# A change to a kernel

A Trainium2 kernel in raw Bass for eight cores. Each change is traced through the code before it is run; then its result is given, and at the end why.

## The inputs

From the reference program:

~~~python
D_MODEL = 1024
BATCH = 8
SEQ = 4096
DEPTH = 1
CHUNK = 64
Q_BLOCK = 128
N_MEM = 256
HEAD_DIM = 64
A_HEADS = 4
A_QK_DIM = HEAD_DIM
A_V_DIM = 2 * HEAD_DIM
B_HEADS = 8
B_DIM = HEAD_DIM
B_LEFT_CHUNKS = 8
B_BAND = B_LEFT_CHUNKS + 1
REL_CLIP = 128
C_HEADS = 4
C_DIM = 128
D_FF = 2816
ROPE_THETA = 10000.0
EPS = 1e-6
NEG = -1e30
N_BRANCH = 3
A_Q = A_HEADS * 2 * A_QK_DIM
A_V = A_HEADS * A_V_DIM
B_W = B_HEADS * B_DIM
C_W = C_HEADS * C_DIM
BRANCH_W = 512
IN_COLS = 2 * A_Q + A_V + 3 * B_W + C_W
def setup_inputs(seed: int = 0) -> dict:
    key = jax.random.key(seed)
    ks = iter(jax.random.split(key, 40))
    L, D, F = DEPTH, D_MODEL, D_FF
    def w(shape, fan_in):
        return jax.random.normal(next(ks), shape, jnp.float32) * (fan_in ** -0.5)
    def gain(shape):
        return 1.0 + 0.01 * jax.random.normal(next(ks), shape, jnp.float32)
    def small(shape, s):
        return s * jax.random.normal(next(ks), shape, jnp.float32)
    return {
        "x": jax.random.normal(next(ks), (BATCH, SEQ, D), jnp.float32),
        "mem": jax.random.normal(next(ks), (BATCH, N_MEM, D), jnp.float32),
        "ffn1_norm": gain((L, D)),
        "ffn1_wg": w((L, D, F), D),
        "ffn1_wu": w((L, D, F), D),
        "ffn1_wd": w((L, F, D), F),
        "mix_norm": gain((L, D)),
        "w_in": w((L, D, IN_COLS), D),
        "a_q_norm": gain((L, A_QK_DIM)),
        "a_k_norm": gain((L, A_QK_DIM)),
        "a_lambda": small((L, 4, A_QK_DIM), 0.1),
        "a_sub_norm": gain((L, A_V_DIM)),
        "b_q_norm": gain((L, B_DIM)),
        "b_k_norm": gain((L, B_DIM)),
        "b_rel_bias": small((L, B_HEADS, 2 * REL_CLIP + 1), 0.1),
        "mem_norm": gain((L, D)),
        "w_mem_kv": w((L, D, 2 * C_W), D),
        "c_q_norm": gain((L, C_DIM)),
        "c_k_norm": gain((L, C_DIM)),
        "w_gate": w((L, D, N_BRANCH * D), D),
        "b_gate": small((L, N_BRANCH * D), 0.01),
        "w_branch": w((L, N_BRANCH, BRANCH_W, D), BRANCH_W),
        "w_out": w((L, D, D), D),
        "ffn2_norm": gain((L, D)),
        "ffn2_wg": w((L, D, F), D),
        "ffn2_wu": w((L, D, F), D),
        "ffn2_wd": w((L, F, D), F),
        "final_norm": gain((L, D)),
    }
~~~

## The kernel

This version passes the check below. Parts that the changes do not touch are left out, as marked.

~~~python
import math
from contextlib import ExitStack
import numpy as np
import concourse.bass as bass
import concourse.mybir as mybir
from concourse.bass_utils import run_bass_kernel_spmd
F32 = mybir.dt.float32
BF16 = mybir.dt.bfloat16
AF = mybir.ActivationFunctionType
ALU = mybir.AluOpType
AX = mybir.AxisListType.X
D = 1024
SEQ = 4096
NMEM = 256
DFF = 2816
NFC = DFF // 128
T = 512
EPS = 1e-6
NSLOT = 4
SLOTW = 4096
LA = 6
LAMBDA_INIT = 0.8 - 0.6 * math.exp(-0.3 * 0)
# ... lines 23 to 29 stand in the diff
NEG = -30000.0
SM_NEGLAM, SM_GSUB, SM_EPS, SM_ONE = 0, 1, 2, 8
CSCALE = 128.0 ** -0.5
def _fm(w, c0, cw=128):
    k = w.shape[0]
    nk = k // 128
    return np.ascontiguousarray(
        w[:, c0:c0 + cw].reshape(nk, 128, cw).transpose(1, 0, 2).reshape(128, nk * cw))
def build_units():
    units = []
    units.append(("mk", 4096))
    units.append(("mv", 4096))
    for f in (1, 2):
        for i in range(11):
            units.append((f"ffn{f}_up{i}", 4096))
        for dc in range(8):
            units.append((f"ffn{f}_dn{dc}", NFC * 128))
        if f == 1:
            for nm in ("ak", "av", "aq", "bk", "bv", "bq", "cq"):
                units.append((f"in_{nm}", 4096))
# ... lines 50 to 57 left out
    for nm, w in units:
# ... lines 59 to 61 left out
UNITS, UOFF, WALLW = build_units()
def build_wall(inp):
# ... lines 64 to 95 left out
    for nm, w in UNITS:
        o, _ = UOFF[nm]
        assert parts[nm].shape == (128, w), (nm, parts[nm].shape, w)
        wall[:, o:o + w] = parts[nm]
    return wall
def build_pvec(inp):
    pv = np.zeros((128, NPV), np.float32)
    def colmajor(v):
        return v.reshape(8, 128).T
    pv[:, PV_FFN1:PV_FFN1 + 8] = colmajor(inp["ffn1_norm"][0])
    pv[:, PV_MIX:PV_MIX + 8] = colmajor(inp["mix_norm"][0])
    pv[:, PV_FFN2:PV_FFN2 + 8] = colmajor(inp["ffn2_norm"][0])
    pv[:, PV_FIN:PV_FIN + 8] = colmajor(inp["final_norm"][0])
    pv[:, PV_MEMN:PV_MEMN + 8] = colmajor(inp["mem_norm"][0])
    bg = inp["b_gate"][0]
    for dc in range(8):
        for n in range(3):
            pv[:, PV_BG + dc * 3 + n] = bg[n * 1024 + dc * 128: n * 1024 + dc * 128 + 128]
    p = np.arange(128)
    pv[:, PV_AQ] = inp["a_q_norm"][0][p % 64]
    pv[:, PV_AK] = inp["a_k_norm"][0][p % 64]
    pv[:, PV_ASUB] = inp["a_sub_norm"][0]
    pv[:, PV_BQ] = inp["b_q_norm"][0][p % 64]
# ... lines 119 to 124 stand in the diff
    cm = np.zeros((128, NCM, 128), np.float32)
    cm[:, CM_INV1024] = 1.0 / 1024
    for b in range(2):
        cm[b * 64:(b + 1) * 64, CM_BD64, b * 64:(b + 1) * 64] = 1.0 / 64
    cm[:, CM_C128] = 1.0 / 128
    cm[:, CM_ONES] = 1.0
    cm[:, CM_IDENT] = np.eye(128, dtype=np.float32)
# ... lines 132 to 138 left out
    cm[:, CM_MASKA] = np.where((k // 64) > (q // 64), NEG, 0.0)
    cm[:, CM_ONESL, 0:64] = 1.0
    cm[:, CM_ONESR, 64:128] = 1.0
    cm[0:64, CM_SEL0, :] = 1.0 / 64
    cm[64:128, CM_SEL1, :] = 1.0 / 64
# ... lines 144 to 157 left out
class Dry:
    def then_inc(self, sem, value=1):
        return self
    def wait_ge(self, sem, value):
        return self
    def matmul(self, *a, **k):
        return self
    def activation(self, *a, **k):
        return self
    def copy(self, *a, **k):
        return self
    def mul(self, *a, **k):
        return self
    def tensor_tensor(self, *a, **k):
        return self
    def scalar_tensor_tensor(self, *a, **k):
        return self
# ... lines 175 to 180 stand in the diff
    def memset(self, *a, **k):
        return self
    def dma_start(self, *a, **k):
        return self
class Waits:
    def __init__(self, e):
        self.e = e
        self.seen = {}
    def wait_ge(self, name, sem, value):
        if value > self.seen.get(name, 0):
            self.seen[name] = value
            self.e.wait_ge(sem, value)
class Values:
# ... lines 194 to 207 left out
    def sig(self, name, *key):
        n = self.count[name] = self.count.get(name, 0) + 1
        assert self.dry or self.value[(name, *key)] == n
        self.value[(name, *key)] = n
        return self._sem(name), 1
# ... lines 213 to 217 left out
    def at(self, name, *key):
        return name, self._sem(name), (self.value.get((name, *key), 1) if self.dry else self.value[(name, *key)])
    def vacant(self, key, bank):
        n = self.tenants[bank]
        assert self.dry or self.bank[key] == (bank, n)
        self.bank[key] = (bank, n)
        self.tenants[bank] += 1
        return f"free{bank}", self._sem(f"free{bank}"), n
    def filled(self, key):
        return self.sig(f"full{self.bank[key][0]}", key)
    def full(self, key):
        return self.at(f"full{self.bank[key][0]}", key)
    def release(self, key):
        return self._sem(f"free{self.bank[key][0]}"), 1
    def released(self, key):
        b, n = self.bank.get(key, (0, 0))
        return f"free{b}", self._sem(f"free{b}"), n + 1
class Rotation:
# ... lines 236 to 241 left out
    def take(self):
        b = self.banks[self.n % len(self.banks)]
        self.n += 1
        return b
JOBS = [(nm, i) for nm in ("ak", "av", "aq", "bk", "bv", "bq", "cq") for i in range(4)]
ROPED = ("ak", "aq")
TOKEN_MAJOR = ("av", "bv")
FM = [i for i, (nm, _) in enumerate(JOBS) if nm not in TOKEN_MAJOR]
RP = [i for i, (nm, _) in enumerate(JOBS) if nm in ROPED]
JOB = {j: i for i, j in enumerate(JOBS)}
JOB_CM = {"ak": CM_BD64, "aq": CM_BD64, "bk": CM_BD64, "bq": CM_BD64, "cq": CM_C128}
JOB_PV = {"ak": PV_AK, "aq": PV_AQ, "bk": PV_BK, "bq": PV_BQ, "cq": PV_CQ}
def build_program(S=SEQ, debug=False):
    NT = S // T
    NKB = S // 128
# ... lines 257 to 261 left out
    cmat_d = nc.dram_tensor("cmat", [128, NCM * 128], F32, kind="ExternalInput").ap()
    cos_d = nc.dram_tensor("cosT", [128, S], F32, kind="ExternalInput").ap()
    sin_d = nc.dram_tensor("sinT", [128, S], F32, kind="ExternalInput").ap()
    btab_d = nc.dram_tensor("btab", [128, 8, 640], F32, kind="ExternalInput").ap()
    outT = nc.dram_tensor("outT", [D, S], F32, kind="ExternalOutput").ap()
    scr = nc.dram_tensor("scr", [128, WALLW], BF16, kind="Internal").ap()
    es = ExitStack()
# ... lines 269 to 275 stand in the diff
    hT = sb("hT", [128, 8, T], BF16)
    U = sb("U", [128, 24, T], BF16)
    wring = sb("wring", [128, NSLOT, SLOTW], BF16)
    cos_sb = sb("cos_sb", [128, T], F32)
    sin_sb = sb("sin_sb", [128, T], F32)
    BT = sb("BT", [128, 8, 640], BF16)
    mkT = sb("mkT", [128, 4, NMEM], BF16)
    mvc = sb("mvc", [128, 2, 512], BF16)
    cm = sb("cm", [128, NCM, 128], BF16)
# ... lines 285 to 290 stand in the diff
    qn = sb("qn", [128, 2, T], BF16)
    ps = [es.enter_context(nc.psum_tensor(f"psb{i}", [128, 512], F32)) for i in range(8)]
    def hid(fc):
        return U[:, fc, :]
    def C(i, m=128):
        return cm[:, i, 0:m]
    def aqT(h):
        return U[:, h, :]
    def bqT(c):
        return U[:, 4 + c, :]
    def cqT(h):
        return U[:, 8 + h, :]
    def oT(n, k):
        return U[:, 12 + 4 * n + k, :]
    def yT(k):
        return U[:, k, :]
    Uf = U[:, 8:24, :].bitcast(F32).rearrange("p (k a) c -> p k (a c)", a=2)
# ... lines 308 to 313 stand in the diff
    def job_dst(t, nm, i):
        if nm == "ak":
            return akT[:, i, t * T:(t + 1) * T]
        if nm == "aq":
            return aqT(i)
        if nm == "bk":
            return bkT[:, i, (t % 2) * T:(t % 2) * T + T]
        if nm == "bq":
            return bqT(i)
# ... lines 323 to 329 stand in the diff
    for dc in range(8):
        per_tile.append(f"gate{dc}")
        if dc % 2 == 0:
            per_tile.append(f"br{dc // 2}")
    per_tile += ["wo0", "wo1"]
    per_tile += [f"ffn2_up{i}" for i in range(11)] + [f"ffn2_dn{dc}" for dc in range(8)]
    stream = ["mk", "mv"] + per_tile * NT
    PT = len(per_tile)
    UIDX = {nm: k for k, (nm, w) in enumerate(UNITS)}
    unit_end = {}
    V = Values()
    sig, dsig, at = V.sig, V.dsig, V.at
    vacant, filled, full, release, released = V.vacant, V.filled, V.full, V.release, V.released
# ... lines 343 to 348 left out
    def bank_of(key):
        return ps[V.bank[key][0]]
    def tick(tails):
        for g in list(tails):
            if next(g, "end") == "end":
                tails.remove(g)
    def pe_program(e):
# ... lines 356 to 365 left out
        def stat_mm(t, n, kc, square):
            key = ("st", t, n)
            if kc == 0:
                q.wait_ge(*vacant(key, 7))
            mm = e.matmul(ps[7][:, :], C(CM_INV1024), square, start=(kc == 0), stop=(kc == 7), skip_group_check=True)
# ... lines 371 to 374 left out
        def memory():
            nb = Rotation(range(8))
# ... lines 377 to 379 left out
            for kc in range(8):
                q.wait_ge(*at("msq", kc // 4))
                mm = e.matmul(ps[b][:, 0:NMEM], C(CM_INV1024), U[:, kc, 0:NMEM], start=(kc == 0), stop=(kc == 7))
            mm.then_inc(*filled(key))
            i = unit("mk")
            for h in range(4):
                key = ("mk", h)
                q.wait_ge(*vacant(key, b := nb.take()))
                for kc in range(8):
                    q.wait_ge(*at("mh", kc))
                    mm = e.matmul(ps[b][:, 0:NMEM], Wv(i, (h * 8 + kc) * 128, 128), hT[:, kc, 0:NMEM],
# ... lines 391 to 398 left out
            for mb in range(2):
                key = ("mv", mb)
                q.wait_ge(*vacant(key, b := nb.take()))
                for kc in range(8):
                    mm = e.matmul(ps[b][:, :], hT[:, kc, mb * 128:(mb + 1) * 128], Wv(i, kc * 512, 512),
# ... lines 404 to 406 left out
        def ffn(t, f):
            nb = Rotation(range(7))
            n_in, n_out = (0, 1) if f == 1 else (2, 3)
            for fc in range(NFC):
                if fc % 2 == 0:
                    i = unit(f"ffn{f}_up{fc // 2}")
                for part in range(2):
                    key = ("gu"[part], t, f, fc)
                    q.wait_ge(*vacant(key, b := nb.take()))
                    for kc in range(8):
                        q.wait_ge(*at("h", t, n_in, kc))
                        mm = e.matmul(ps[b][:, :], Wv(i, ((2 * (fc % 2) + part) * 8 + kc) * 128, 128), hT[:, kc, :],
# ... lines 419 to 421 left out
            for dc in range(8):
# ... lines 423 to 425 left out
                for fc in range(NFC):
                    q.wait_ge(*released(("u", t, f, fc)))
                    mm = e.matmul(ps[b][:, :], Wv(i, fc * 128, 128), hid(fc), start=(fc == 0), stop=(fc == NFC - 1))
                mm.then_inc(*filled(key))
# ... lines 430 to 435 left out
        def projections(t):
            nb = Rotation(range(8))
            slot = {}
            for step in range(len(JOBS) + 2):
                if step < len(JOBS):
                    nm, ci = JOBS[step]
# ... lines 442 to 445 left out
                    q.wait_ge(*vacant(key, b := nb.take()))
                    for kc in range(8):
                        q.wait_ge(*at("h", t, 1, kc))
                        if nm in TOKEN_MAJOR:
                            mm = e.matmul(ps[b][:, :], hT[:, kc, ci * 128:(ci + 1) * 128], Wv(i, kc * 512, 512),
                                          start=(kc == 0), stop=(kc == 7))
                        else:
                            mm = e.matmul(ps[b][:, :], Wv(i, (ci * 8 + kc) * 128, 128), hT[:, kc, :],
                                          start=(kc == 0), stop=(kc == 7))
                    mm.then_inc(*filled(key))
                    unit_end[i] = key
                if step - 1 in FM:
                    key = ("hs", t, step - 1)
                    q.wait_ge(*vacant(key, b := nb.take()))
                    q.wait_ge(*at("hsq", t, step - 1))
                    e.matmul(ps[b][:, :], C(JOB_CM[JOBS[step - 1][0]]), sqh[:, FM.index(step - 1) % 2, :],
                             start=True, stop=True).then_inc(*filled(key))
                if step - 2 in RP:
                    key = ("rt", t, step - 2)
                    q.wait_ge(*vacant(key, b := nb.take()))
                    q.wait_ge(*released(("pj", t, step - 2)))
# ... lines 467 to 539 stand in the diff
            for cc in range(4):
                bo = (cc % 2) * 2
                q.wait_ge(*vacant(("bO", t, cc), bo))
                q.wait_ge(*vacant(("bs", t, cc), bo + 1))
                q.wait_ge(*released(("pj", t, JOB["bq", cc])))
                q.wait_ge(*released(("pj", t, JOB["bk", cc])))
                q.wait_ge(*released(("pj", t, JOB["bv", 3])))
                for half in range(2):
                    rows = slice(half * 64, half * 64 + 64)
                    hb = 2 * cc + half
                    def weighted(k):
                        j = js[k]
                        _, _, c0, c1 = b_cols(t, j)
                        E = etmp[:, ((cc * 2 + half) * len(js) + k) % 6, c0:c1]
                        q.wait_ge(*at("bE", t, cc, half, j))
                        e.matmul(ps[bo][rows, c0:c1], bvc[:, j % 8, hb * 64:(hb + 1) * 64], E, start=(k == 0),
                                 stop=(k == len(js) - 1), skip_group_check=True, tile_position=(0, half * 64))
                        e.matmul(ps[bo + 1][rows, c0:c1], C(CM_ONES, 64), E, start=(k == 0),
                                 stop=(k == len(js) - 1), skip_group_check=True,
                                 tile_position=(0, half * 64)).then_inc(*sig("bpv", t, cc, half, j))
                    for k, j in enumerate(js):
                        _, _, c0, c1 = b_cols(t, j)
                        key = ("bS", t, cc, half, j)
                        q.wait_ge(*vacant(key, b := nb.take()))
                        e.matmul(ps[b][:, c0:c1], bkT[rows, cc, (j % 8) * 128:(j % 8 + 1) * 128], bqT(cc)[rows, c0:c1],
                                 start=True, stop=True).then_inc(*filled(key))
# ... lines 566 to 572 left out
        def attention_c(t):
            nb = Rotation((4, 5, 6, 7))
            for h in range(4):
                bo = (h % 2) * 2
                q.wait_ge(*released(("pj", t, JOB["cq", h])))
                q.wait_ge(*released(("mk", h)))
                q.wait_ge(*released(("mv", 1)))
                for mb in range(2):
                    key = ("cS", t, h, mb)
                    q.wait_ge(*vacant(key, b := nb.take()))
                    e.matmul(ps[b][:, :], mkT[:, h, mb * 128:(mb + 1) * 128], cqT(h),
                             start=True, stop=True).then_inc(*filled(key))
                q.wait_ge(*vacant(("cO", t, h), bo))
                q.wait_ge(*vacant(("cs", t, h), bo + 1))
                for mb in range(2):
                    E = etmp[:, (2 * h + mb) % 6, :]
                    q.wait_ge(*released(("cS", t, h, mb)))
                    e.matmul(ps[bo][:, :], mvc[:, mb, h * 128:(h + 1) * 128], E, start=(mb == 0), stop=(mb == 1))
                    mm = e.matmul(ps[bo + 1][:, :], C(CM_ONES), E, start=(mb == 0), stop=(mb == 1))
                    mm.then_inc(*sig("cpv", t, h, mb))
        def gates(t):
            nb = Rotation(range(7))
            for dc in range(8):
# ... lines 596 to 598 left out
                for n in range(3):
                    key = ("pg", t, dc, n)
                    q.wait_ge(*vacant(key, b := nb.take()))
                    for kc in range(8):
                        mm = e.matmul(ps[b][:, :], Wv(i, (n * 8 + kc) * 128, 128), hT[:, kc, :],
                                      start=(kc == 0), stop=(kc == 7))
                    mm.then_inc(*filled(key))
                unit_end[i] = key
                for n in range(3):
                    key = ("pb", t, dc, n)
# ... lines 609 to 615 stand in the diff
                                      start=(kc == 0), stop=(kc == 3))
                    mm.then_inc(*filled(key))
                unit_end[ib] = key
            for dc in range(8):
                if dc % 4 == 0:
                    i = unit(f"wo{dc // 4}")
                key = ("po", t, dc)
                q.wait_ge(*vacant(key, b := nb.take()))
                for kc in range(8):
                    q.wait_ge(*at("y", t, kc))
                    mm = e.matmul(ps[b][:, :], Wv(i, ((dc % 4) * 8 + kc) * 128, 128), yT(kc),
                                  start=(kc == 0), stop=(kc == 7))
                mm.then_inc(*filled(key))
# ... lines 629 to 635 left out
        for t in range(NT):
# ... lines 637 to 641 left out
            tails, nb = [], Rotation((3, 4, 5, 6, 7))
# ... lines 643 to 647 left out
    def act_program(e):
        q = Waits(e)
        def setup():
            q.wait_ge(*at("lamsum", 1))
            e.activation(out=sm[:, 6:8], in_=sm[:, 4:6], func=AF.Exp).then_inc(*sig("lamexp"))
# ... lines 653 to 662 left out
        def memory():
# ... lines 664 to 670 left out
            for h in range(4):
                key = ("mk", h)
                q.wait_ge(*full(key))
                e.activation(out=sqh[:, h % 2, 0:NMEM], in_=bank_of(key)[:, 0:NMEM], func=AF.Square,
                             scale=1.0).then_inc(*sig("mksq", h))
                q.wait_ge(*full(("mkst", h)))
                if h >= 2:
                    q.wait_ge(*released(("mk", h - 2)))
                rstd(ftmp[:, h % 2, 0:NMEM], bank_of(("mkst", h))[:, 0:NMEM], ("mkst", h), "mkr", h)
            for mb in range(2):
                q.wait_ge(*full(("mv", mb)))
                e.copy(out=mvc[:, mb, :], in_=bank_of(("mv", mb))[:, :]).then_inc(*release(("mv", mb)))
        def x_square(t, n, dc, key):
            q.wait_ge(*released(key))
            if dc >= 2:
                q.wait_ge(*at("statmm", t, n, dc - 2))
            e.activation(out=U[:, 22 + dc % 2, :], in_=x_sb[:, dc, :], func=AF.Square,
                         scale=1.0).then_inc(*sig("xsq", t, n, dc))
        def norm(t, n):
            key = ("st", t, n)
            q.wait_ge(*full(key))
# ... lines 692 to 695 left out
            rstd(rn, bank_of(key)[:, :], key, "r", t, n)
        def ffn(t, f):
            for fc in range(NFC):
                sg = ftmp[:, fc % 3, :]
                if fc >= 3:
                    q.wait_ge(*released(("u", t, f, fc - 3)))
                q.wait_ge(*full(("g", t, f, fc)))
                e.activation(out=sg, in_=bank_of(("g", t, f, fc))[:, :], func=AF.Exp,
                             scale=-1.0).then_inc(*sig("sig1", t, f, fc))
                q.wait_ge(*at("sig1", t, f, fc))
                e.activation(out=sg, in_=sg, func=AF.Ln, bias=one_ap, scale=1.0).then_inc(*sig("sig2", t, f, fc))
                q.wait_ge(*at("sig2", t, f, fc))
                e.activation(out=sg, in_=sg, func=AF.Exp, scale=-1.0).then_inc(*sig("sig3", t, f, fc))
            n = 1 if f == 1 else 3
            for dc in range(8):
                x_square(t, n, dc, ("dn", t, f, dc))
            norm(t, n)
        def projections(t):
            for step in range(len(JOBS) + 1):
                if step < len(JOBS):
# ... lines 716 to 722 stand in the diff
                        if m >= 2:
                            q.wait_ge(*full(("hs", t, FM[m - 2])))
                        e.activation(out=sqh[:, m % 2, :], in_=bank_of(key)[:, :], func=AF.Square,
                                     scale=1.0).then_inc(*sig("hsq", t, step))
                if step - 1 in FM:
                    m = FM.index(step - 1)
                    q.wait_ge(*full(("hs", t, step - 1)))
                    if m >= 2:
# ... lines 731 to 760 stand in the diff
            for h in range(4):
                for j in range(nkb):
                    c0 = max(j - 4 * t, 0) * 128
                    if h * nkb + j >= 3:
                        ph, pj = divmod(h * nkb + j - 3, nkb)
                        q.wait_ge(*at("apv", t, ph, pj))
                    for comp in range(2):
                        key = ("aS", t, h, j, comp)
                        q.wait_ge(*full(key))
                        e.activation(out=etmp[:, ((h * nkb + j) * 2 + comp) % 6, c0:T], in_=bank_of(key)[:, c0:T],
                                     func=AF.Exp, scale=0.125).then_inc(*release(key))
                    tick(tails)
                while tails:
                    tick(tails)
                g = a_tail(t, h)
                next(g)
                tails.append(g)
        def b_tail(t, cc):
            rb = ftmp[:, 3 + cc % 2, :]
            q.wait_ge(*at("bpv", t, cc, 1, 4 * t + 3))
            if cc >= 2:
                q.wait_ge(*released(("bO", t, cc - 2)))
            e.activation(out=rb, in_=ps[(cc % 2) * 2 + 1][:, :], func=AF.Ln, scale=1.0).then_inc(*release(("bs", t, cc)))
            yield
            q.wait_ge(*released(("bs", t, cc)))
            e.activation(out=rb, in_=rb, func=AF.Exp, scale=-1.0).then_inc(*sig("br", t, cc))
            yield
        def attention_b(t, tails):
            js = b_blocks(t)
            order = [(cc, half, j) for cc in range(4) for half in range(2) for j in js]
            for n, (cc, half, j) in enumerate(order):
                _, _, c0, c1 = b_cols(t, j)
                key = ("bS", t, cc, half, j)
                if n >= 6:
                    q.wait_ge(*at("bpv", t, *order[n - 6]))
                q.wait_ge(*full(key))
                e.activation(out=etmp[:, n % 6, c0:c1], in_=bank_of(key)[:, c0:c1], func=AF.Exp,
                             scale=0.125).then_inc(*release(key))
# ... lines 799 to 805 left out
        def attention_c(t):
            for h in range(4):
                rc = ftmp[:, h % 2, :]
                for mb in range(2):
# ... lines 810 to 813 left out
                    e.activation(out=etmp[:, (2 * h + mb) % 6, :], in_=bank_of(key)[:, :], func=AF.Exp,
                                 scale=CSCALE).then_inc(*release(key))
# ... lines 816 to 818 left out
                e.activation(out=rc, in_=ps[(h % 2) * 2 + 1][:, :], func=AF.Ln, scale=1.0).then_inc(*release(("cs", t, h)))
                q.wait_ge(*released(("cs", t, h)))
                e.activation(out=rc, in_=rc, func=AF.Exp, scale=-1.0).then_inc(*sig("cr", t, h))
        def gates(t):
            for dc in range(8):
                for n in range(3):
                    key = ("pg", t, dc, n)
                    gf = ftmp[:, n, :]
                    if n < 2:
                        q.wait_ge(*released(("cO", t, 2 + n)))
                    q.wait_ge(*full(key))
                    e.activation(out=gf, in_=bank_of(key)[:, :], func=AF.Exp, bias=smb[:, dc * 3 + n:dc * 3 + n + 1],
                                 scale=-1.0).then_inc(*release(key))
                    q.wait_ge(*released(key))
                    e.activation(out=gf, in_=gf, func=AF.Ln, bias=one_ap, scale=1.0).then_inc(*sig("gate2", t, dc, n))
# ... lines 834 to 836 left out
                    e.activation(out=etmp[:, (dc * 3 + n) % 6, :], in_=gf, func=AF.Exp,
                                 scale=-1.0).then_inc(*sig("gate3", t, dc, n))
# ... lines 839 to 843 left out
        for t in range(NT):
            for kc in range(0, 8, 2):
                q.wait_ge(*at(f"xl{kc // 4}", t))
                e.activation(out=U[:, kc, :], in_=x_sb[:, kc, :], func=AF.Square,
                             scale=1.0).then_inc(*sig("x0sqa", t, kc))
# ... lines 849 to 852 left out
            attention_a(t, tails)
            attention_b(t, tails)
            attention_c(t)
            gates(t)
            ffn(t, 2)
    def dve_program(e):
        q = Waits(e)
# ... lines 860 to 868 stand in the diff
            for g in range(2):
                o = PV_LAM + 128 * g
                e.tensor_tensor(out=lamt[:, 64 * g:64 * g + 64], in0=pv[:, o:o + 64], in1=pv[:, o + 64:o + 128],
                                op=ALU.mult).then_inc(*sig("lammul", g))
            for g in range(2):
                q.wait_ge(*at("lammul", g))
                e.reduce_sum(out=sm[:, 4 + g:5 + g], in_=lamt[:, 64 * g:64 * g + 64], axis=AX).then_inc(*sig("lamsum", g))
            q.wait_ge(*at("lamexp"))
            e.scalar_tensor_tensor(out=sm[:, SM_NEGLAM:SM_NEGLAM + 1], in0=sm[:, 7:8], scalar=-LAMBDA_INIT,
                                   in1=sm[:, 6:7], op0=ALU.add, op1=ALU.subtract).then_inc(*sig("neglam"))
# ... lines 879 to 881 left out
        def memory():
            q.wait_ge(*at("mr"))
            for kc in range(8):
                e.scalar_tensor_tensor(out=hT[:, kc, 0:NMEM], in0=x_sb[:, kc, 0:NMEM], scalar=gain(PV_MEMN + kc),
                                       in1=rn[:, 0:NMEM], op0=ALU.mult, op1=ALU.mult).then_inc(*sig("mh", kc))
            for h in range(4):
                q.wait_ge(*at("mkr", h))
                e.scalar_tensor_tensor(out=mkT[:, h, :], in0=bank_of(("mk", h))[:, 0:NMEM], scalar=gain(PV_CK),
                                       in1=ftmp[:, h % 2, 0:NMEM], op0=ALU.mult,
                                       op1=ALU.mult).then_inc(*release(("mk", h)))
        def norm(t, n):
            q.wait_ge(*at("r", t, n))
            if n == 0 and t == 0:
                q.wait_ge(*full(("mv", 1)))
            for kc in range(8):
                dst = hT[:, kc, :] if n < 3 else Uf[:, kc, :]
                e.scalar_tensor_tensor(out=dst, in0=x_sb[:, kc, :], scalar=gain(NORM_GAIN[n] + kc), in1=rn,
                                       op0=ALU.mult, op1=ALU.mult).then_inc(*sig("h", t, n, kc))
        def ffn(t, f):
            for fc in range(NFC):
# ... lines 902 to 904 left out
                e.tensor_tensor(out=sg, in0=sg, in1=bank_of(kg)[:, :], op=ALU.mult).then_inc(*release(kg))
                q.wait_ge(*full(ku))
                q.wait_ge(*released(kg))
                if f == 1 and fc == 8 and t > 0:
                    q.wait_ge(*at("st", t - 1))
                e.tensor_tensor(out=hid(fc), in0=sg, in1=bank_of(ku)[:, :], op=ALU.mult).then_inc(*release(ku))
            for dc in range(8):
                key = ("dn", t, f, dc)
                q.wait_ge(*full(key))
                e.scalar_tensor_tensor(out=x_sb[:, dc, :], in0=bank_of(key)[:, :], scalar=0.5, in1=x_sb[:, dc, :],
                                       op0=ALU.mult, op1=ALU.add).then_inc(*release(key))
            norm(t, 1 if f == 1 else 3)
        def projections(t):
            for step in range(len(JOBS) + 2):
                if step - 1 in FM:
                    nm, ci = JOBS[step - 1]
# ... lines 921 to 923 left out
                    if nm in ROPED:
                        k = RP.index(step - 1)
                        dst = qn[:, k % 2, :]
                        if k >= 2:
                            q.wait_ge(*full(("rt", t, RP[k - 2])))
                            q.wait_ge(*at("t1", t, RP[k - 2]))
                    q.wait_ge(*at("hr", t, step - 1))
                    e.scalar_tensor_tensor(out=dst, in0=bank_of(key)[:, :], scalar=gain(JOB_PV[nm]),
                                           in1=ftmp[:, m % 2, :], op0=ALU.mult, op1=ALU.mult).then_inc(*release(key))
                if step - 2 in RP:
                    i = step - 2
                    nm, ci = JOBS[i]
                    t1, t2 = ftmp[:, 2 + RP.index(i) % 2, :], ftmp[:, 4, :]
                    key = ("rt", t, i)
                    q.wait_ge(*at("sin", t))
                    q.wait_ge(*full(key))
                    if RP.index(i) >= 1:
                        q.wait_ge(*at("rope", t, RP[RP.index(i) - 1]))
                    e.tensor_tensor(out=t2, in0=bank_of(key)[:, :], in1=sin_sb[:, :], op=ALU.mult).then_inc(*release(key))
                    q.wait_ge(*at("t1", t, i))
# ... lines 944 to 979 stand in the diff
                for j in range(4 * t + 4):
                    tick(tails)
                while tails:
                    tick(tails)
                g = a_tail(t, h)
                next(g)
                tails.append(g)
        def b_tail(t, cc):
            yield
            yield
            q.wait_ge(*at("br", t, cc))
            e.tensor_tensor(out=oT(1, cc), in0=ps[(cc % 2) * 2][:, :], in1=ftmp[:, 3 + cc % 2, :],
                            op=ALU.mult).then_inc(*release(("bO", t, cc)))
            yield
        def attention_b(t, tails):
            js = b_blocks(t)
            order = [(cc, half, j) for cc in range(4) for half in range(2) for j in js]
            for n, (cc, half, j) in enumerate(order):
                qlo, qhi, c0, c1 = b_cols(t, j)
                E = etmp[:, n % 6, c0:c1]
                q.wait_ge(*at("btexp"))
                q.wait_ge(*released(("bS", t, cc, half, j)))
                e.tensor_tensor(out=E, in0=E, in1=BT[:, 2 * cc + half, (qlo - j) * 128:(qhi - j + 1) * 128],
                                op=ALU.mult).then_inc(*sig("bE", t, cc, half, j))
# ... lines 1004 to 1010 left out
        def attention_c(t):
            for h in range(4):
                q.wait_ge(*at("cr", t, h))
                e.tensor_tensor(out=oT(2, h), in0=ps[(h % 2) * 2][:, :], in1=ftmp[:, h % 2, :],
                                op=ALU.mult).then_inc(*release(("cO", t, h)))
        def gates(t):
            fa, fb = ftmp[:, 3, :], ftmp[:, 4, :]
# ... lines 1018 to 1112 left out
        for i, nm in enumerate(stream):
# ... lines 1114 to 1128 left out
    for name in V.names:
        V.sem[name] = es.enter_context(nc.semaphore(f"s_{name}"))
    block = es.enter_context(nc.Block())
    @block.tensor
    def _(e):
        pe_program(e)
    @block.scalar
    def _(e):
        act_program(e)
    @block.vector
    def _(e):
        dve_program(e)
    @block.gpsimd
    def _(e):
        pool_program(e)
    @block.sync
    def _(e):
# ... lines 1146 to 1155 left out
def make_shared(inputs, S=SEQ):
    inp = {k: np.asarray(v, dtype=np.float32) for k, v in inputs.items() if k not in ("x", "mem")}
# ... lines 1158 to 1166 left out
def kernel(**inputs):
    x = np.asarray(inputs["x"])
    B, S, _ = x.shape
# ... lines 1170 to 1177 left out
~~~

## The check

Each version is built for the chip and then run in the instruction-level simulator with its race detector on. The run must end, and the outputs must be finite and agree with the reference within bounds. A version can fail by a data race, a semaphore race, a deadlock, NaN or inf, wrong values, a read of memory that it has not written, or a refusal by the build. The simulator fills memory that was never written with NaN and refuses most reads of bytes that still belong to an earlier tile.

## Change 1, to the kernel above

~~~diff
--- before.py
+++ after.py
@@ -23,7 +23,9 @@
 PV_FFN1, PV_MIX, PV_FFN2, PV_FIN, PV_MEMN = 0, 8, 16, 24, 32
 PV_BG = 40
 PV_AQ, PV_AK, PV_ASUB, PV_BQ, PV_BK, PV_CQ, PV_CK = 64, 65, 66, 67, 68, 69, 70
-PV_LAM = 71
+PV_SUBROW = 72
+PV_LAM = 200
+AVW = 130
 NPV = PV_LAM + 256
 CM_INV1024, CM_BD64, CM_C128, CM_ONES, CM_IDENT, CM_ROT, CM_MASKA, CM_ONESL, CM_ONESR, CM_SEL0, CM_SEL1 = range(11)
 NCM = 11
@@ -119,6 +121,7 @@
     pv[:, PV_BK] = inp["b_k_norm"][0][p % 64]
     pv[:, PV_CQ] = inp["c_q_norm"][0]
     pv[:, PV_CK] = inp["c_k_norm"][0]
+    pv[:, PV_SUBROW:PV_SUBROW + 128] = inp["a_sub_norm"][0].reshape(1, 128)
     pv[:, PV_LAM:PV_LAM + 256] = inp["a_lambda"][0].reshape(1, 256)
     return pv
 def build_consts(S):
@@ -175,6 +178,8 @@
     def tensor_scalar(self, *a, **k):
         return self
     def tensor_copy(self, *a, **k):
+        return self
+    def reciprocal(self, *a, **k):
         return self
     def reduce_sum(self, *a, **k):
         return self
@@ -269,7 +274,7 @@
     def sb(name, shape, dt):
         return es.enter_context(nc.sbuf_tensor(name, shape, dt))
     akT = sb("akT", [128, 4, S], BF16)
-    avc = sb("avc", [128, NKB, 512], BF16)
+    avc = sb("avc", [128, NKB, 4, AVW], BF16)
     bkT = sb("bkT", [128, 4, 1024], BF16)
     bvc = sb("bvc", [128, 8, 512], BF16)
     x_sb = sb("x_sb", [128, 8, T], F32)
@@ -285,6 +290,7 @@
     pv = sb("pv", [128, NPV], F32)
     sm = sb("sm", [128, 16], F32)
     smb = sb("smb", [128, 24], F32)
+    asm = sb("asm", [128, 16], F32)
     sqh = sb("sqh", [128, 2, T], BF16)
     ftmp = sb("ftmp", [128, 6, T], F32)
     etmp = sb("etmp", [128, 6, T], BF16)
@@ -308,6 +314,11 @@
     xflat = x_sb[:, :, :].rearrange("p a b -> p (a b)")
     rn = ftmp[:, 5, :]
     eps_ap = sm[:, SM_EPS:SM_EPS + 1]
+    oraw = ftmp[:, 0:3, :].rearrange("p a b -> p (a b)")[:, 0:1032].rearrange("p (a c) -> p a c", c=129)
+    odiff = ftmp[:, 5, :].rearrange("p (a c) -> p a c", c=128)
+    osqr = oraw[:, 0:4, 0:128]
+    onorm = sqh[:, 0, :].rearrange("p (a c) -> p a c", c=128)
+    gsub_row = pv[:, PV_SUBROW:PV_SUBROW + 128]
     one_ap = sm[:, SM_ONE:SM_ONE + 1]
     def gain(col):
         return pv[:, col:col + 1]
@@ -323,7 +334,7 @@
         if nm == "cq":
             return cqT(i)
         if nm == "av":
-            return avc[:, t * 4 + i, :]
+            return avc[:, t * 4 + i, :, 0:128]
         return bvc[:, (t * 4 + i) % 8, :]
     per_tile = [f"ffn1_up{i}" for i in range(11)] + [f"ffn1_dn{dc}" for dc in range(8)]
     per_tile += ["in_ak", "in_av", "in_aq", "in_bk", "in_bv", "in_bq", "in_cq"]
@@ -467,73 +478,65 @@
                     e.matmul(ps[b][:, :], C(CM_ROT), qn[:, RP.index(step - 2) % 2, :],
                              start=True, stop=True).then_inc(*filled(key))
         def a_tail(t, h, nb):
-            yield
-            yield
-            yield
-            q.wait_ge(*at("arlo", t, h))
-            for comp in range(2):
-                key = ("bc", t, h, comp)
-                q.wait_ge(*vacant(key, b := nb.take()))
-                sel = C(CM_SEL0 if comp == 0 else CM_SEL1)
-                e.matmul(ps[b][:, :], sel, sqh[:, 0, :], start=True, stop=False)
-                e.matmul(ps[b][:, :], sel, sqh[:, 1, :], start=False, stop=True).then_inc(*filled(key))
-            yield
-            yield
-            yield
-            yield
-            key = ("ost", t, h)
+            for _ in range(11):
+                yield
+            key = ("otr", t, h)
             q.wait_ge(*vacant(key, b := nb.take()))
-            q.wait_ge(*at("osq", t, h))
-            e.matmul(ps[b][:, :], C(CM_C128), sqh[:, 0, :], start=True, stop=True).then_inc(*filled(key))
-            yield
-            yield
+            q.wait_ge(*at("onorm", t, h))
+            for qb in range(4):
+                mm = e.matmul(ps[b][:, qb * 128:qb * 128 + 128], onorm[:, qb, :], C(CM_IDENT), start=(qb == 0),
+                              stop=(qb == 3), skip_group_check=True)
+            mm.then_inc(*filled(key))
             yield
         def attention_a(t, tails, nb):
             nkb = 4 * t + 4
-            for h in range(4):
+            order = [(h, j) for h in range(4) for j in range(nkb)]
+            q.wait_ge(*at("vones"))
+            def weighted(n):
+                h, j = order[n]
+                qb0 = max(j - 4 * t, 0)
+                if j == 0:
+                    for x in range(3):
+                        q.wait_ge(*vacant(("ao", t, h, x), x))
+                if j >= 4 * t:
+                    q.wait_ge(*released(("pj", t, JOB["av", j - 4 * t])))
+                for comp in range(2):
+                    E = etmp[:, (2 * n + comp) % 6, :]
+                    q.wait_ge(*released(("aS", t, h, j, comp)))
+                    for qb in range(qb0, 4):
+                        g = 4 * comp + qb
+                        mm = e.matmul(ps[g // 3][:, (g % 3) * 129:(g % 3) * 129 + 129], E[:, qb * 128:qb * 128 + 128],
+                                      avc[:, j, h, 0:129], start=(j == 0 and g % 3 == 0), stop=(j == nkb - 1),
+                                      skip_group_check=True)
+                mm.then_inc(*sig("apv", t, h, j))
+            for n, (h, j) in enumerate(order):
                 q.wait_ge(*at("rope", t, JOB["aq", h]))
                 q.wait_ge(*at("rope", t, JOB["ak", h]))
-                def weighted(j):
-                    c0 = max(j - 4 * t, 0) * 128
-                    if j == 0:
-                        for x in range(3):
-                            q.wait_ge(*vacant(("ao", t, h, x), x))
-                    if j >= 4 * t:
-                        q.wait_ge(*released(("pj", t, JOB["av", j - 4 * t])))
-                    vj = avc[:, j, h * 128:(h + 1) * 128]
-                    E = [etmp[:, ((h * nkb + j) * 2 + x) % 6, c0:T] for x in range(2)]
-                    q.wait_ge(*released(("aS", t, h, j, 0)))
-                    e.matmul(ps[0][:, c0:T], vj, E[0], start=(j == 0), stop=(j == nkb - 1), skip_group_check=True)
-                    q.wait_ge(*released(("aS", t, h, j, 1)))
-                    e.matmul(ps[1][:, c0:T], vj, E[1], start=(j == 0), stop=(j == nkb - 1), skip_group_check=True)
-                    e.matmul(ps[2][:, c0:T], C(CM_ONESL), E[0], start=(j == 0), stop=False, skip_group_check=True)
-                    e.matmul(ps[2][:, c0:T], C(CM_ONESR), E[1], start=False, stop=(j == nkb - 1),
-                             skip_group_check=True).then_inc(*sig("apv", t, h, j))
-                for j in range(nkb):
-                    c0 = max(j - 4 * t, 0) * 128
-                    diag = j >= 4 * t
-                    bs = []
-                    for comp in range(2):
-                        q.wait_ge(*vacant(("aS", t, h, j, comp), b := nb.take()))
-                        bs.append(b)
-                    for comp in range(2):
-                        rows = slice(comp * 64, comp * 64 + 64)
-                        mm = e.matmul(ps[bs[comp]][:, c0:T], akT[rows, h, j * 128:(j + 1) * 128], aqT(h)[rows, c0:T],
-                                      start=True, stop=not diag, skip_group_check=True)
-                        if diag:
-                            mm = e.matmul(ps[bs[comp]][:, c0:c0 + 128], C(CM_IDENT), C(CM_MASKA), start=False,
-                                          stop=True, skip_group_check=True)
-                        mm.then_inc(*filled(("aS", t, h, j, comp)))
-                    if j >= 2:
-                        weighted(j - 2)
-                    tick(tails)
-                weighted(nkb - 2)
-                weighted(nkb - 1)
-                while tails:
-                    tick(tails)
-                g = a_tail(t, h, nb)
-                next(g)
-                tails.append(g)
+                c0 = max(j - 4 * t, 0) * 128
+                diag = j >= 4 * t
+                bs = []
+                for comp in range(2):
+                    q.wait_ge(*vacant(("aS", t, h, j, comp), b := nb.take()))
+                    bs.append(b)
+                for comp in range(2):
+                    rows = slice(comp * 64, comp * 64 + 64)
+                    mm = e.matmul(ps[bs[comp]][:, c0:T], akT[rows, h, j * 128:(j + 1) * 128], aqT(h)[rows, c0:T],
+                                  start=True, stop=not diag, skip_group_check=True)
+                    if diag:
+                        mm = e.matmul(ps[bs[comp]][:, c0:c0 + 128], C(CM_IDENT), C(CM_MASKA), start=False,
+                                      stop=True, skip_group_check=True)
+                    mm.then_inc(*filled(("aS", t, h, j, comp)))
+                if n >= 2:
+                    weighted(n - 2)
+                tick(tails)
+                if j == nkb - 1:
+                    while tails:
+                        tick(tails)
+                    g = a_tail(t, h, nb)
+                    next(g)
+                    tails.append(g)
+            weighted(len(order) - 2)
+            weighted(len(order) - 1)
         def attention_b(t, tails, nb):
             nb.over((4, 5, 6, 7))
             js = b_blocks(t)
@@ -609,7 +612,7 @@
                     q.wait_ge(*vacant(key, b := nb.take()))
                     for kc in range(4):
                         if n == 0:
-                            q.wait_ge(*at("oa", t, kc))
+                            q.wait_ge(*released(("otr", t, kc)))
                         else:
                             q.wait_ge(*released((("bO", "cO")[n - 1], t, kc)))
                         mm = e.matmul(ps[b][:, :], Wv(ib, (((dc % 2) * 3 + n) * 4 + kc) * 128, 128), oT(n, kc),
@@ -716,7 +719,10 @@
                     nm, ci = JOBS[step]
                     key = ("pj", t, step)
                     q.wait_ge(*full(key))
-                    if nm in TOKEN_MAJOR:
+                    if nm == "av":
+                        e.copy(out=job_dst(t, nm, ci),
+                               in_=bank_of(key)[:, :].rearrange("p (a c) -> p a c", c=128)).then_inc(*release(key))
+                    elif nm == "bv":
                         e.copy(out=job_dst(t, nm, ci), in_=bank_of(key)[:, :]).then_inc(*release(key))
                     else:
                         m = FM.index(step)
@@ -731,30 +737,21 @@
                         q.wait_ge(*released(("pj", t, FM[m - 2])))
                     rstd(ftmp[:, m % 2, :], bank_of(("hs", t, step - 1))[:, :], ("hs", t, step - 1), "hr", t, step - 1)
         def a_tail(t, h):
-            rr = ftmp[:, 2, :]
+            yield
+            yield
+            yield
             if h >= 1:
-                q.wait_ge(*at("oa", t, h - 1))
+                q.wait_ge(*released(("otr", t, h - 1)))
             q.wait_ge(*at("apv", t, h, 4 * t + 3))
-            e.copy(out=ftmp[:, 0, :], in_=ps[0][:, :]).then_inc(*release(("ao", t, h, 0)))
-            e.activation(out=rr, in_=ps[2][:, :], func=AF.Ln, scale=1.0).then_inc(*release(("ao", t, h, 2)))
-            yield
-            q.wait_ge(*released(("ao", t, h, 2)))
-            e.activation(out=rr, in_=rr, func=AF.Exp, scale=-1.0).then_inc(*sig("ar", t, h))
-            yield
-            yield
-            yield
-            yield
-            yield
-            q.wait_ge(*at("od", t, h))
-            e.activation(out=sqh[:, 0, :], in_=ftmp[:, 0, :], func=AF.Square, scale=1.0).then_inc(*sig("osq", t, h))
-            yield
-            yield
-            key = ("ost", t, h)
-            q.wait_ge(*full(key))
-            e.activation(out=rr, in_=bank_of(key)[:, :], func=AF.Ln, bias=eps_ap, scale=1.0).then_inc(*release(key))
-            yield
-            q.wait_ge(*released(key))
-            e.activation(out=rr, in_=rr, func=AF.Exp, scale=-0.5).then_inc(*sig("or", t, h))
+            e.copy(out=oraw[:, 6:8, :], in_=ps[2][:, 0:258].rearrange("p (a c) -> p a c", c=129)).then_inc(
+                *release(("ao", t, h, 2)))
+            for _ in range(5):
+                yield
+            q.wait_ge(*at("oss", t, h))
+            e.activation(out=asm[:, 12:16], in_=asm[:, 8:12], func=AF.Ln, bias=eps_ap,
+                         scale=1.0 / 128).then_inc(*sig("oln", t, h))
+            q.wait_ge(*at("oln", t, h))
+            e.activation(out=asm[:, 12:16], in_=asm[:, 12:16], func=AF.Exp, scale=-0.5).then_inc(*sig("or", t, h))
             yield
         def attention_a(t, tails):
             nkb = 4 * t + 4
@@ -860,9 +857,10 @@
         def setup():
             e.memset(eps_ap, EPS).then_inc(*sig("eps"))
             e.memset(one_ap, 1.0).then_inc(*sig("ones"))
+            e.memset(avc[:, :, :, 128:129], 1.0).then_inc(*sig("vones"))
             q.wait_ge(*at("pv"))
-            e.tensor_scalar(out=sm[:, SM_GSUB:SM_GSUB + 1], in0=gain(PV_ASUB), scalar1=1.0 - LAMBDA_INIT,
-                            scalar2=None, op0=ALU.mult)
+            e.tensor_scalar(out=gsub_row, in0=gsub_row, scalar1=1.0 - LAMBDA_INIT, scalar2=None,
+                            op0=ALU.mult).then_inc(*sig("gsub"))
             e.tensor_scalar(out=smb[:, :], in0=pv[:, PV_BG:PV_BG + 24], scalar1=-1.0, scalar2=None,
                             op0=ALU.mult).then_inc(*sig("bneg"))
             lamt = ftmp[:, 0, 0:128]
@@ -944,36 +942,37 @@
                     q.wait_ge(*released(key))
                     e.tensor_tensor(out=job_dst(t, nm, ci), in0=t1, in1=t2, op=ALU.add).then_inc(*sig("rope", t, i))
         def a_tail(t, h):
-            fa, fb, rr = ftmp[:, 0, :], ftmp[:, 1, :], ftmp[:, 2, :]
+            yield
             q.wait_ge(*at("apv", t, h, 4 * t + 3))
-            e.tensor_copy(out=fb, in_=ps[1][:, :]).then_inc(*release(("ao", t, h, 1)))
-            yield
-            yield
-            q.wait_ge(*at("ar", t, h))
-            e.tensor_copy(out=sqh[:, 0, :], in_=rr).then_inc(*sig("arhi", t, h))
-            q.wait_ge(*at("arhi", t, h))
-            e.tensor_tensor(out=sqh[:, 1, :], in0=rr, in1=sqh[:, 0, :], op=ALU.subtract).then_inc(*sig("arlo", t, h))
-            yield
-            yield
-            q.wait_ge(*released(("ao", t, h, 0)))
-            q.wait_ge(*released(("ao", t, h, 1)))
-            for comp, f in ((0, fa), (1, fb)):
-                key = ("bc", t, h, comp)
-                q.wait_ge(*full(key))
-                e.tensor_tensor(out=f, in0=f, in1=bank_of(key)[:, :], op=ALU.mult).then_inc(*release(key))
-            yield
-            q.wait_ge(*released(("bc", t, h, 0)))
-            q.wait_ge(*released(("bc", t, h, 1)))
-            e.scalar_tensor_tensor(out=fa, in0=fb, scalar=sm[:, SM_NEGLAM:SM_NEGLAM + 1], in1=fa, op0=ALU.mult,
-                                   op1=ALU.add).then_inc(*sig("od", t, h))
-            yield
-            yield
-            yield
-            yield
+            for x in range(2):
+                e.tensor_copy(out=oraw[:, 3 * x:3 * x + 3, :],
+                              in_=ps[x][:, 0:387].rearrange("p (a c) -> p a c", c=129)).then_inc(*release(("ao", t, h, x)))
+            for x in range(3):
+                q.wait_ge(*released(("ao", t, h, x)))
+            e.reciprocal(out=asm[:, 0:8], in_=oraw[:, :, 128]).then_inc(*sig("orec", t, h))
+            q.wait_ge(*at("orec", t, h))
+            e.tensor_scalar(out=asm[:, 4:8], in0=asm[:, 4:8], scalar1=sm[:, SM_NEGLAM:SM_NEGLAM + 1], scalar2=None,
+                            op0=ALU.mult).then_inc(*sig("olam", t, h))
+            q.wait_ge(*at("olam", t, h))
+            e.tensor_tensor(out=oraw[:, :, 0:128], in0=oraw[:, :, 0:128],
+                            in1=asm[:, 0:8].unsqueeze(2).to_broadcast([128, 8, 128]), op=ALU.mult).then_inc(*sig("osc", t, h))
+            q.wait_ge(*at("osc", t, h))
+            e.tensor_tensor(out=odiff, in0=oraw[:, 0:4, 0:128], in1=oraw[:, 4:8, 0:128],
+                            op=ALU.add).then_inc(*sig("od", t, h))
+            q.wait_ge(*at("od", t, h))
+            e.tensor_tensor(out=osqr, in0=odiff, in1=odiff, op=ALU.mult).then_inc(*sig("osq", t, h))
+            q.wait_ge(*at("osq", t, h))
+            e.reduce_sum(out=asm[:, 8:12], in_=osqr, axis=AX).then_inc(*sig("oss", t, h))
             yield
             q.wait_ge(*at("or", t, h))
-            e.scalar_tensor_tensor(out=oT(0, h), in0=fa, scalar=sm[:, SM_GSUB:SM_GSUB + 1], in1=rr, op0=ALU.mult,
-                                   op1=ALU.mult).then_inc(*sig("oa", t, h))
+            for qb in range(4):
+                mm = e.scalar_tensor_tensor(out=onorm[:, qb, :], in0=odiff[:, qb, :], scalar=asm[:, 12 + qb:13 + qb],
+                                            in1=gsub_row, op0=ALU.mult, op1=ALU.mult)
+            mm.then_inc(*sig("onorm", t, h))
+            yield
+            key = ("otr", t, h)
+            q.wait_ge(*full(key))
+            e.tensor_copy(out=oT(0, h), in_=bank_of(key)[:, :]).then_inc(*release(key))
             yield
         def attention_a(t, tails):
             for h in range(4):
~~~

### Trace

1. The diff, hunk by hunk.
 - Constants: PV_SUBROW=72, PV_LAM=200, AVW=130, so NPV=456.
 - `build_pvec` fills columns 72..199 with the sub-norm row; `Dry` gains `reciprocal`.
 - `avc` becomes [128, NKB, 4, 130]; new `asm` [128,16]; views `oraw` (ftmp 0..2, 1032 floats), `odiff` (ftmp 5), `osqr` (inside oraw), `onorm` (sqh 0), `gsub_row`.
 - `job_dst` for av writes columns 0:128.
 - PE: the tail becomes 11 yields and then `otr`; `weighted` uses E as the stationary operand into banks 0..2, and the lookahead runs across heads.
 - Gates wait for the release of `otr`. ACT copies av through a 3-D view.
 - ACT tail: three yields, then the bank 2 copy, later Ln and Exp on `asm`.
 - DVE setup: memset of the ones column, `gsub`. DVE tail: one yield, then the copies of banks 0 and 1, reciprocal, scale, difference, square, reduce, `onorm`, `oT`.

2. Space in bytes per partition, over every `sb`: akT 32768, avc 32·4·130·2 = 33280, bkT 8192, bvc 8192, x_sb 16384, hT 8192, U 24576, wring 32768, cos and sin 4096, BT 10240, mkT and mvc 4096, cm 2816, pv 1824, sm/smb/asm 224, sqh 2048, ftmp 12288, etmp 6144, qn 2048. The sum is 210176. The Trainium skill's SBUF page gives about 208 KiB usable. It fits with about 2,600 bytes over.

3. pv columns: PV_CK is 70, the row takes 72..199, lambda 200..455. Nothing overlaps. `gsub_row` is scaled in place after `at("pv")`, and its readers are on the same engine, behind DVE's own wait for `lammul`, which an instruction after the scaling signals.

4. Do the eight accumulators fit their banks? g = 4·comp+qb gives banks 0 (g 0,1,2), 1 (g 3,4,5) and 2 (g 6,7). Columns reach 2·129+129 = 387 of 512. At j=0, `start` falls on g = 0, 3 and 6, each the first issued in its bank, since comp 0 issues 0..3 and comp 1 issues 4..7. The Trainium skill's PSUM page says that `first_mm` clears the bits of the whole bank and later matmuls overwrite where bits are clear. So g=1 overwrites, and j=1 adds. `stop` reaches only g=3 and g=7; the same page says `last_mm` has no observable effect, and the group check is skipped.

5. Is the ones column written before it is read? `e.memset(avc[:, :, :, 128:129], 1.0)` signals `vones`, and PE executes `q.wait_ge(*at("vones"))` first. Column 129 is never read (`0:129`). The av copy leaves column 128 alone. These reads are covered.

6. etmp slots: PE reads (2n+comp)%6 with n = h·nkb+j; ACT writes the same slot after `apv` of n-3. At n=5, ACT waits for n=2, which PE issues as `weighted(2)` in iteration 4. This matches.

7. Could ACT's early write of `oraw[:, 6:8]`, in ftmp 1 and 2, race with the projections' DVE reads? It waits for `apv` of head 0. Scores rotate over banks 3..7 and `ao` takes 0..2, so PE first waited for all eight banks to be vacated, the cq readers included. That orders it for h=0; for h≥1 `released(("otr", t, h - 1))` does, since DVE's last act in the tail is that release.

8. Head boundaries at t=0, nkb=4. PE at n=3 (h=0, j=3) issues scores, then `weighted(1)`, and creates tail 0. n=4 issues scores and `weighted(2)`; n=5 scores and `weighted(3)`, the last of head 0; n=6 issues scores, then `weighted(4)`, which waits for `ao` of head 0 to be released. DVE's tail: `next(g)` stops at the new first `yield`; the tick at j=0 of head 1 waits for `apv(0,3)` and copies banks 0 and 1. DVE's loop over j contains only ticks, so nothing else holds it. ACT's fourth resume falls at j=2, after the exps of n=6, whose scores precede `weighted(4)`. Bank 2 is then released. No cycle within the heads.

9. The drain at the end of head 1: PE's tail 0 reaches `otr` and waits for `onorm`; DVE needs `or`; ACT, after exp of n=7 (needs `apv` n=4, issued at n=6), drains its tail and signals `or` from `oss`. The chain ends.

10. The last head has no next head in attention_a. When do its banks become free? On PE, after n=15, `weighted(14)` and `weighted(15)` follow, so `apv(t,3,3)` comes. Then attention_b: `nb.over((4, 5, 6, 7))`, `js = b_blocks(t)`, and directly in `for cc in range(4)`:
 `q.wait_ge(*vacant(("bO", t, cc), bo))` with bo=0, then `("bs", t, cc)` on bank 1.
 `vacant` returns free0 with the count of all earlier tenants, so it needs the release of ao(t,3,0). The score matmuls of bS come after these waits.

11. Who releases ao(t,3,0)? Only DVE: `*release(("ao", t, h, x))` for x in 0, 1, after the tail's first `yield`. DVE's attention_a at h=3 does `g = a_tail(t, h)`, `next(g)`, `tails.append(g)` and ends. `next(g)` runs to that first `yield` and copies nothing. The removed code had `tensor_copy(out=fb, in_=ps[1]...)` before its first yield, and ACT's tail likewise copied bank 0 and read bank 2 before its own, so all three banks were freed inside `next`.

12. Does DVE tick tail 3 before needing PE? DVE's attention_b at n=0 executes `q.wait_ge(*at("btexp"))`, then `q.wait_ge(*released(("bS", t, cc, half, j)))`, with no tick printed ahead of it. That release comes from ACT's exp of bS, after `q.wait_ge(*full(key))`, which comes from PE's score matmul, which stands behind the free0 wait. The tail is resumed after the tensor_tensor at the earliest.
 Cycle: PE waits for free0 (DVE), DVE waits for the bS release (ACT), ACT waits for the filled bS (PE).

13. Could a hidden tick break it? The hidden rest of DVE's attention_b follows the blocking wait. DVE's per-tile loop is left out; ACT's printed one calls `attention_a(t, tails)` and `attention_b(t, tails)` with nothing between, and tails are passed on precisely to be resumed inside.

14. The remaining operands: `onorm` and CM_IDENT are both bf16 for the transposing matmul; `reciprocal`, the broadcast multiply and the reduce are on SBUF fp32; each tensor_copy or copy has one PSUM input. The `oT` copy is waited for through `released(("otr", t, kc))`. Nothing there fails earlier.

15. Forecast: the PSUM packing, ones column and space close. The moved first release of banks 0 and 1 closes a three-engine cycle at t=0, entering attention_b, and it does not depend on timing. A hang is expected; only an unseen tick between the two attentions would avert it.

Verdict before the run: it deadlocks (chance of passing: 6 in 100).

### Result

The version deadlocked.

~~~text
DeadlockException: Deadlock detected!
simulate(): machine quiescent with 5 timeline(s) still parked — deadlock:
  Core 0: PE waits for ACT, ACT waits for PE.
  Core 0: PE is stuck at I-1325 (EventSemaphore, just before kernel.py:567): s_free0 (Sem101) is 20 and must be >= 21. ACT I-27072 (Activation, kernel.py:827) would add 1, but comes 133 instructions after I-26939, where ACT is stuck; 293 more instructions would add to it.
  Core 0: ACT is stuck at I-26939 (EventSemaphore, just before kernel.py:794): s_full7 (Sem120) is 17 and must be >= 18. PE I-1328 (Matmult, kernel.py:567) would add 1, but comes 3 instructions after I-1325, where PE is stuck; 447 more instructions would add to it.
  Core 0: DVE is stuck at I-37162 (EventSemaphore, just before kernel.py:1001): s_free7 (Sem119) is 17 and must be >= 18. ACT I-26940 (Activation, kernel.py:794) would add 1, but comes 1 instruction after I-26939, where ACT is stuck; 447 more instructions would add to it.
  Core 0: SP is stuck at I-43334 (EventSemaphore, just before kernel.py:1120): s_full2 (Sem110) is 17 and must be >= 18. PE I-1567 (Matmult, kernel.py:606) would add 1, but comes 242 instructions after I-1325, where PE is stuck; 232 more instructions would add to it.
  Core 0: PL is stuck at I-43011 (EventSemaphore, just before kernel.py:1065): s_w0 (Sem104) is 128 and must be >= 144. SP I-43335 (DMACopy, kernel.py:1120) would add 16, but comes 1 instruction after I-43334, where SP is stuck; 110 more instructions would add to it.
~~~

## Trying a fix

Steps 10 to 12 found it: PE's s_free0 wait at 21 lacks DVE's release of ("ao", 0, 3, 0); ACT's line 827 is merely a later adder. s_full7 at 17 precedes the first bS. DVE's shortened spacing likewise makes attention_b await ACT and PE too early.

~~~diff
--- before.py
+++ after.py
@@ -943,9 +943,10 @@
                     e.tensor_tensor(out=job_dst(t, nm, ci), in0=t1, in1=t2, op=ALU.add).then_inc(*sig("rope", t, i))
         def a_tail(t, h):
-            yield
             q.wait_ge(*at("apv", t, h, 4 * t + 3))
             for x in range(2):
                 e.tensor_copy(out=oraw[:, 3 * x:3 * x + 3, :],
                               in_=ps[x][:, 0:387].rearrange("p (a c) -> p a c", c=129)).then_inc(*release(("ao", t, h, x)))
+            for _ in range(4):
+                yield
             for x in range(3):
                 q.wait_ge(*released(("ao", t, h, x)))
@@ -965,4 +966,6 @@
             e.reduce_sum(out=asm[:, 8:12], in_=osqr, axis=AX).then_inc(*sig("oss", t, h))
             yield
+            for _ in range(4):
+                yield
             q.wait_ge(*at("or", t, h))
             for qb in range(4):
@@ -970,4 +973,6 @@
                                             in1=gsub_row, op0=ALU.mult, op1=ALU.mult)
             mm.then_inc(*sig("onorm", t, h))
+            yield
+            yield
             yield
             key = ("otr", t, h)
~~~

DVE now frees banks 0 and 1 inside `next(g)`. Counting resumes after it, ACT frees bank 2 at 3, DVE computes at 4, ACT signals `or` at 8, DVE `onorm` at 9, PE fills `otr` at 11 and DVE copies it at 12. Each wait thus follows its producer. The hidden ticks of attention_b likely run once per block on every engine; that, and later races or values the hang concealed, are the remaining risks. Space and semaphore counts stay unchanged. Chance of passing: 82 in 100.

The patched version passed the check.

The run confirms that freeing banks 0 and 1 in `next(g)`, together with the new spacing, removes the deadlock without a new race or wrong values; the patched version was not run on a chip. The patch cures the fault and adds no semaphore wait, but gives up deferring those two copies. The spacing was not tested alone and rests on a guess at unprinted ticks; the t=0 in the cause rests on left-out lines too.

## Why change 1 failed

The rule is in the code: `vacant` makes PE's bO wait for every earlier tenant of bank 0. The earlier tenants are likely memory 2, ffn 8, projections 7 and `ao` 4, which gives the wait's count and t=0. Before the change ACT and DVE read the `ao` banks in front of their tails' first `yield`, so the last head's `next(g)` freed the banks before either of these two engines entered attention_b.

The spacing guards a second wait, which no run showed: with one yield, DVE would likely wait for `or` early in attention_b, while ACT signals it only at its eighth tick. With one tick per block, ACT must first get through scores that PE likely issues only after `weighted` calls that wait for a later `bE` of DVE.

A chip would hang as well: these are real semaphore waits, and the Trainium skill's hang page lists unsatisfiable waits as a cause.

The trace in hindsight. The forecast was right. Steps 10 to 12 decided it and hold: the free0 wait ahead of the scores, the sole release behind the first `yield`, and DVE's wait without a tick before it. Recounted: 210176 bytes with about 2,600 spare, 387 columns, and ACT's fourth resume at j=2. Step 13 rested on unprinted lines; the count of `s_free0`, one short while DVE was already parked on `s_free7`, shows that no tick had resumed the last tail. The trace stopped short of the later `or` wait against ACT's eight ticks. The step 4 packing stands in the patched version too.

To carry over. When a change moves a bank release behind a generator's first `yield`, follow the last head: check that the resume which frees the bank comes before any wait depending on the next phase's use of it.
